# A change to a kernel

A Trainium2 kernel in raw Bass. Each change is traced through the code before it is run; then its result is given, and at the end why.

## The inputs

From the reference program:

~~~python
D_MODEL = 1024
BATCH = 1
SEQ = 512
DEPTH = 1
POOL_WINDOWS = (2, 4, 8, 16)
POOL_GROUPS = len(POOL_WINDOWS)
POOL_GROUP_DIM = D_MODEL // 16
POOL_WIDTH = POOL_GROUPS * POOL_GROUP_DIM
ATTN_PATTERNS = ((128, 1), (512, 4), (2048, 16))
N_ATTN_GROUPS = len(ATTN_PATTERNS)
HEAD_DIM = 64
HEADS_PER_GROUP = 4
N_ATTN_HEADS = N_ATTN_GROUPS * HEADS_PER_GROUP
ATTN_WIDTH = N_ATTN_HEADS * HEAD_DIM
ATTN_OUT_WIDTH = HEADS_PER_GROUP * HEAD_DIM
ROPE_THETA = 10000.0
BLOCK = 128
N_BRANCHES = 2
IN_WIDTH = POOL_WIDTH + 3 * ATTN_WIDTH + N_BRANCHES * D_MODEL
D_FF = ((8 * D_MODEL // 3 + 255) // 256) * 256
N_MOD = 9
EPS = 1e-6
DEPTH_2 = 2
N_MIXERS = 2
N_CONV_LAYERS = (DEPTH_2 + N_MIXERS - 1) // N_MIXERS
N_ATTN_LAYERS = DEPTH_2 // N_MIXERS
CONV_WIDTH = 3
N_HEADS = 16
KV_LATENT = 128
N_IDX_HEADS = 8
IDX_DIM = 64
TOPK_MAX = 256
Q_BLOCK = 128
ATTN_IN_WIDTH = N_HEADS * KV_LATENT + KV_LATENT + N_IDX_HEADS * IDX_DIM + IDX_DIM + N_IDX_HEADS
N_BUCKETS = 32
def setup_inputs(seed=0):
    out = dict(first_inputs(seed))
    for name, value in second_inputs(seed + 1).items():
        if name != "x":
            out[name + "_2"] = value
    return out
def setup_inputs(seed=0):
    import zlib
    import numpy as np
    out = dict(_drawn_inputs(seed))
    spreads = {}
    factors = {'g_norm_ffn1': 4.297,
     'g_norm_mix': 4.205,
     'pool_scale': 2.729,
     'g_norm_ffn2': 4.483,
     'kv_norm_g_2': 8.0,
     'kidx_ln_g_2': 8.0,
     'kidx_ln_b_2': 8.0,
     'router_bg_2': 6.78,
     'router_be_2': 8.0}
    for name, (base, spread) in spreads.items():
        noise = np.random.default_rng([zlib.crc32(name.encode()), seed]).standard_normal(out[name].shape)
        drawn = base * np.exp(spread * noise) if base else spread * noise
        out[name] = __import__('jax').numpy.asarray(drawn.astype(out[name].dtype))
    for name, factor in factors.items():
        out[name] = (out[name] * factor).astype(out[name].dtype)
    return out
~~~

## The kernel

This version passes the check below. Parts that the changes do not touch are left out, as marked.

~~~python
from contextlib import ExitStack
import numpy as np
import concourse.bass as bass
from concourse import mybir
F32 = mybir.dt.float32
I32 = mybir.dt.int32
U32 = mybir.dt.uint32
F32R = mybir.dt.float32r
ALU = mybir.AluOpType
ACT = mybir.ActivationFunctionType
AXX = mybir.AxisListType.X
P = 128
SEQ = 512
D = 1024
KT = D // P
TT = SEQ // P
# ... lines 17 to 41 left out
QUADS = EXPERTS // QUAD
# ... lines 43 to 46 left out
ADA_FIRST = 8
ADA_FFN = 32
ADA_ALL = 36
ADA_STEPS = KT + 1
MIX = 22
PC = {}
# ... lines 53 to 55 left out
    PC[_name] = _at
    _at += _n
N_PARAM = _at
CC = {}
# ... lines 60 to 65 left out
N_KEEP = CC["rot"]
def constants():
# ... lines 68 to 90 left out
    for tile in range(2):
        for half in range(2):
            w = 2 ** (1 + 2 * tile + half)
            at = CC["recip"] + tile * SEQ
# ... lines 95 to 103 left out
class Steps:
    def __init__(self, eng, sem):
        self.eng, self.sem, self.n = eng, sem, 0
    def did(self, ins):
        self.n += 1
        ins.then_inc(self.sem, 1)
    def wait(self):
        self.eng.wait_ge(self.sem, self.n)
def build(nc, A, out):
    with ExitStack() as ctx:
# ... lines 114 to 116 left out
        def sem(name):
            if name not in _sems:
                _sems[name] = ctx.enter_context(nc.semaphore(name))
            return _sems[name]
        H = sb("H", [P, KT, SEQ])
        HT = H[:].rearrange("p k s -> p (k s)").rearrange("p (t d) -> p t d", t=TT)
        with nc.sbuf_tensor("U", [P, KT, SEQ], F32) as U:
# ... lines 124 to 127 left out
        keep = sb("keep", [P, N_KEEP])
        par = sb("par", [P, N_PARAM])
        mod = sb("mod", [P, 72])
        gains = sb("gains", [P, 24])
        gates = sb("gates", [P, 24])
        csil = sb("csil", [P, KT])
# ... lines 134 to 138 left out
        ones = sb("ones", [P, P])
# ... lines 140 to 148 left out
        with nc.sbuf_tensor("arena", [P, 28544], F32) as arena, nc.sbuf_tensor("ring", [P, RING, CHUNK], F32) as ring:
# ... lines 150 to 152 left out
        bank = [ctx.enter_context(nc.psum_tensor(f"bank{i}", [P, 512], F32)) for i in range(8)]
        ident = keep[:, CC["ident"]:CC["ident"] + P]
        causal = keep[:, CC["causal"]:CC["causal"] + P]
        before = keep[:, CC["before"]:CC["before"] + P]
        counting = keep[:, CC["count"]:CC["count"] + 2 * MAX_TURNS]
        lane = keep[:, CC["lane"]:CC["lane"] + P]
        invf = keep[:, CC["invf"]:CC["invf"] + 1]
        def area(at, *shape):
            n = int(np.prod(shape))
            assert at + n <= 28544, (at, shape)
            v = arena[:, at:at + n]
            if len(shape) == 2:
                v = v.rearrange("p (a b) -> p a b", a=shape[0])
            if len(shape) == 3:
                v = v.rearrange("p (a b c) -> p a b c", a=shape[0], b=shape[1])
            return v
        def rounded(at, a, b):
            assert at + a * b <= 28544
            return parts[:, at:at + a * b].rearrange("p (a b) -> p a b", a=a)
        def col(name, i=0):
            return par[:, PC[name] + i:PC[name] + i + 1]
        spread = nc.dram_tensor("bias_spread", [P, HEADS2, 640], F32, kind="Internal").ap()
        scratch = nc.dram_tensor("bias_rows", [HEADS2, 640], F32, kind="Internal").ap()
        lnrows = nc.dram_tensor("ln_rows", [8, D], F32, kind="Internal").ap()
# ... lines 177 to 182 stand in the diff
        UM = (ring_low[:, 4:6].rearrange("p r c -> p (r c)").rearrange("p (k s) -> p k s", k=KT),
              SEL[:].rearrange("p t d -> p (t d)").rearrange("p (k s) -> p k s", k=KT))
        UQ = (ring_low[:, 0:2].rearrange("p r c -> p (r c)").rearrange("p (k s) -> p k s", k=KT), UM[1])
        WHM = rounded(14432, 3, CHUNK)
        WHG = rounded(20576, 1, CHUNK)
# ... lines 188 to 213 left out
        LROW = area(28160, P)
# ... lines 215 to 268 left out
        ROW2 = area(27440, D)
# ... lines 270 to 279 left out
            return (bank[2 * t % 4], bank[2 * t % 4 + 1]) if j == 1 else (bank[t], bank[4 + t])
        def ln_col(j, which, k):
            return col(("ln1_", "ln2_")[j % 2] + which, 8 * (j // 2) + k)
        def tall(w, c0, n):
            return w[:, c0:c0 + n].rearrange("(k p) n -> p k n", p=P)
        def flat(w, k0, nk, c0, n):
# ... lines 286 to 292 stand in the diff
        first = {}
        def outs(stream, name, w, kts):
            first[name] = len(stream)
            n = 0
            for half in range(2):
                for k0 in range(0, kts, 4):
                    n += 1
# ... lines 300 to 314 stand in the diff
            for c in range(FT // 2):
# ... lines 316 to 322 stand in the diff
        mix_at, ada_mix = {}, {}
        for c, n in [(7, 4)] + [(c, 6 + 2 * c) for c in range(7)] + [(8, MIX), (9, MIX)]\
                + [(10 + g, MIX + 2 + 2 * g) for g in range(8)]:
            mix_at[c] = len(stream_a)
            stream_a.append((tall(A["w_in"], 256 * c, 256), KT, 256, "mix_tile", n))
            if 2 <= c < 2 + ADA_ALL - ADA_FFN:
                ada_mix[ADA_FFN + c - 2] = len(stream_a)
                ada_chunks(1)
        first["branch"] = len(stream_a)
        stream_a.append((flat(A["w_pool_branch"], 0, 2, 0, 1024), 2, 1024, "merge_ab", 8))
        stream_a.append((flat(A["w_attn_branch"], 0, 2, 0, 1024), 2, 1024, "merge_ab", 8))
        outs(stream_a, "mix_out", A["w_out"], KT)
        ffn_stream(1)
        first["conv"] = len(stream_a)
        for j in range(4):
            for which, at in enumerate((1024, 2048, 0)):
                stream_a.append((tall(A["conv_w_in"], at + 256 * j, 256), KT, 256,
                                 ("conv_c", "conv_h", "conv_b")[which], 2 * j + 2))
        outs(stream_a, "conv_out", A["conv_w_out"], KT)
        first["dsa"] = 0
        for n, c in enumerate((8, 9, 10)):
            stream_b.append((tall(A["attn_w_in"], 256 * c, 256 if c < 10 else 200), KT, 256 if c < 10 else 200,
                             ("qi_mm", "qi_mm", "kv_mm")[n], (1, 3, 2)[n]))
        for c in range(8):
            stream_b.append((tall(A["attn_w_in"], 256 * c, 256), KT, 256, "dsa_q", 2 * c + 2))
# ... lines 348 to 353 stand in the diff
                return (n - first["mix"]) % 4
            if n < first["branch"]:
                return 2 + (n - mix_at[10]) % 2
            if n < first["ffn1"]:
                return (2, 0, 3, 1, 4, 5)[n - first["branch"]]
            return (n - first["ffn1"]) % RING
        def slot_b(n):
            if n < 3:
                return n
            return 4 - n % 2 if n < first["dsa_out"] else (n - first["dsa_out"]) % RING
        slots = {"a": [slot_a(n) for n in range(len(stream_a))], "b": [slot_b(n) for n in range(len(stream_b))]}
        held, loads = [None] * RING, [0] * RING
        freed, count, last_use = {"a": [], "b": []}, {"a": [], "b": []}, {}
        for which in "ab":
            for n, slot in enumerate(slots[which]):
                if which == "a" and n == first["branch"]:
                    held[0], held[1], held[4], held[5] = [("mix_tile", MIX + v) for v in (14, 16, 16, 16)]
                if which == "b" and n == first["dsa_out"]:
                    held[0], held[1], held[2], held[5] = [("dsa_q", v) for v in (16, 16, 16, 14)]
                freed[which].append(held[slot])
                held[slot] = streams[which][n][3:]
                loads[slot] += 1
                count[which].append(loads[slot])
            last_use[which] = list(held)
        splits, split_at = [], {}
        for name, which, ns in [
                ("ffn0", "a", [ffn_at(0, c) + w for c in range(FT // 2) for w in range(2)]),
                ("ffn0_out", "a", range(first["ffn0_out"], first["ffn0_out"] + 12)),
                ("mix", "a", [mix_at[c] for c in (0, 1, 2, 3, 4, 5, 6, 8, 9)]),
                ("gates", "a", [mix_at[10 + g] for g in range(8)]),
                ("mix_out", "a", range(first["mix_out"], first["mix_out"] + 4)),
# ... lines 385 to 392 left out
        tiles_at, n_ = {}, 0
# ... lines 394 to 436 left out
        def chunk(which, n):
            _, nk, cols, _, _ = streams[which][n]
            return wview(slots[which][n], nk, cols)
        def landed(eng, which, n, more=0):
            eng.wait_ge(sem(f"w_{slots[which][n]}"), 16 * count[which][n] + more)
# ... lines 442 to 450 left out
        def _(sp):
# ... lines 452 to 461 left out
            for n in range(len(stream_a)):
                if n == 2:
                    sp.dma_start(xtok, A["x"].rearrange("a (t p) d -> p (a t) d", p=P)).then_inc(sem("x_in"), 16)
# ... lines 465 to 468 left out
            for layer in range(2):
                used = last_use["ab"[layer]]
# ... lines 471 to 478 left out
                sp.wait_ge(sem("t_low"), tiles_at[name] + (2 * HEADS2 if layer else KT))
# ... lines 480 to 508 left out
        def _(pool):
# ... lines 510 to 514 left out
            pool.dma_start(posi, A["positions"][0].partition_broadcast(P)).then_inc(sem("rows"), 16)
            pool.wait_ge(sem("ffn_a"), 2)
            for l in range(2):
# ... lines 518 to 521 left out
                pool.dma_start(rbias[:, l, 0:GROUPS], A["router_bg"][l].partition_broadcast(P)).then_inc(sem("rows"), 16)
                pool.dma_start(rbias[:, l, GROUPS:72], A["router_be"][l].partition_broadcast(P)).then_inc(sem("rows"), 16)
            pool.dma_start(kvg[:], A["kv_norm_g"][0].partition_broadcast(P)).then_inc(sem("rows"), 16)
            pool.dma_start(lng[:], A["kidx_ln_g"][0].partition_broadcast(P)).then_inc(sem("rows"), 16)
            pool.dma_start(lnb[:], A["kidx_ln_b"][0].partition_broadcast(P)).then_inc(sem("rows"), 16)
            pool.wait_ge(sem("side_out"), 1)
            pool.dma_start(lnrows.rearrange("v (k p) -> (v k) p", p=P), LROW[0:64]).then_inc(sem("ln_vectors"), 16)
# ... lines 529 to 532 left out
            for name, dst in (("rot", rotm), ("mod4", mod4)):
                pool.dma_start(dst, A["consts"][:, CC[name]:CC[name] + P]).then_inc(mixc, 16)
# ... lines 535 to 539 left out
            st.wait()
            for g in range(4):
                r = 64 * (g % 2)
                pool.dma_start(wpool[r:r + 64, g // 2, r:r + 64], A["w_pool"][g]).then_inc(sem("wpool"), 16)
# ... lines 544 to 548 left out
            st.wait()
            N = slice(16, 528)
            st.did(pool.tensor_tensor(PS2[:, :, N], PB[:, :, N], PB[:, :, 15:527], ALU.add))
            st.wait()
            st.did(pool.tensor_tensor(PS4[:, :, N], PS2[:, :, N], PS2[:, :, 14:526], ALU.add))
            st.wait()
            st.did(pool.tensor_tensor(PD[0:64, 0], PS2[0:64, 0, N], PRC[0:64, 0], ALU.mult))
            st.wait()
            st.did(pool.tensor_tensor(PD[64:P, 0], PS4[64:P, 0, N], PRC[64:P, 0], ALU.mult))
            st.wait()
            st.did(pool.tensor_tensor(PS2[:, 1, N], PS4[:, 1, N], PS4[:, 1, 12:524], ALU.add))
            st.wait()
            st.did(pool.tensor_tensor(PD[0:64, 1], PS2[0:64, 1, N], PRC[0:64, 1], ALU.mult))
            st.wait()
            st.did(pool.tensor_tensor(PS4[64:P, 1, N], PS2[64:P, 1, N], PS2[64:P, 1, 8:520], ALU.add))
            st.wait()
            st.did(pool.tensor_tensor(PD[64:P, 1], PS4[64:P, 1, N], PRC[64:P, 1], ALU.mult))
            st.wait()
            pool.tensor_tensor(PD, PD, PB[:, :, N], ALU.subtract).then_inc(sem("pool_d"), 1)
            for layer in range(2):
# ... lines 569 to 576 left out
                for t in range(TT):
                    if t == 0:
                        st.wait()
                    pool.tensor_tensor(HT[:, t], HT[:, t], ROWS[:, 1], ALU.add).then_inc(sem("resid"), 1)
                if layer == 0:
# ... lines 582 to 585 left out
                    pool.dma_start(RB[0:BUCKETS], A["rel_bias"]).then_inc(sem("bias_dma"), 16)
# ... lines 587 to 597 left out
                    st.wait()
# ... lines 599 to 603 left out
        def _(act):
            st = Steps(act, sem("act_step"))
            A_ = nc.scalar.activation
            act.dma_start(par[:], A["params"]).then_inc(sem("par"), 16)
            act.dma_start(keep[:], A["consts"][:, 0:N_KEEP]).then_inc(sem("keep"), 16)
            def evac(dst, src, s):
                A_(dst, src, ACT.Copy).then_inc(sem(s), 1)
            act.wait_ge(sem("par"), 16)
            A_(csil[:], par[:, PC["c"]:PC["c"] + KT], ACT.Silu).then_inc(sem("csil"), 1)
            act.wait_ge(sem("x_in"), 16)
# ... lines 614 to 616 left out
            for k in range(KT):
                act.wait_ge(sem("x_tp"), k + 1)
                evac(H[:, k], bank[k % 4][:], "x_h")
            def weights_high(i, j=None, more=0):
                which, n = splits[i]
                landed(act, which, n, more)
                if i >= WBUF and high_free(i):
                    s, v = high_free(i)
                    act.wait_ge(sem(s), v if j is None else j)
                buf, nk, cols = high(i)
                A_(buf, ring[:, slots[which][n], 0:nk * cols], ACT.Copy).then_inc(sem("w_high"), 1)
            def tile_high(dst, src):
                A_(dst, src, ACT.Copy).then_inc(sem("t_high"), 1)
            def out_high(name, kts, rhs, dst, ready, norm_no=None):
                n = 2 * -(-kts // 4)
                for q in range(n):
# ... lines 633 to 646 left out
                    if q == n // 2 + 1 and norm_no is not None:
                        squares(norm_no, range(4))
            def squares(i, tiles):
                for k in tiles:
                    act.wait_ge(sem("h"), 8 * (i - 1) + k + 1)
                    A_(U[:, k], H[:, k], ACT.Square).then_inc(sem("squares"), 1)
            def norm(i, shift, split=False):
                if i == 0:
                    act.wait_ge(sem("pool_step"), 4)
                    st.wait()
                A_(small[:, 56:57], epsc[:, 0:1], ACT.Sqrt)
                if i:
                    squares(i, range(4, KT))
                    act.wait_ge(sem("sumsq"), i)
                A_(small[:, 48:52], bank[0][:, 0:4] if i else small[:, 60:64], ACT.Sqrt, scale=1.0 / D,
                   bias=epsc[:, 0:1]).then_inc(sem("root"), 1)
                if i == 0:
                    weights_high(0)
# ... lines 665 to 670 stand in the diff
                        A_(UP[0][:, k], U[:, k], ACT.Identity, bias=shift(k)).then_inc(sem("t_high"), 1)
                        continue
                    A_(U[:, k], U[:, k], ACT.Identity, bias=shift(k)).then_inc(sem("u"), 1)
                    if k:
                        act.wait_ge(sem("u"), k)
                        tile_high(UM[0][:, k - 1], U[:, k - 1])
                if i == 1:
                    act.wait_ge(sem("u"), KT)
                    tile_high(UM[0][:, KT - 1], U[:, KT - 1])
            def ffn(i):
                a, silu, base, s0 = sem("ffn_a"), sem("ffn_silu"), FT * i, split_at[f"ffn{i}"]
                def tile(j, r):
                    act.wait_ge(a, j + (base + 1))
                    dst = G[:, j] if isinstance(j, int) else G[:, bass.ds(j, 1)].rearrange("p a s -> p (a s)")
# ... lines 685 to 689 left out
                with act.Fori(0, 3) as it:
                    for r in range(3):
                        more = it * (16 if i else 32)
                        weights_high(s0 + 4 + 2 * r, it * 6 + (base + 2 * r + 2), more)
                        for s in range(2):
                            tile(it * 6 + (2 + 2 * r + s), s)
                        weights_high(s0 + 5 + 2 * r, it * 6 + (base + 2 * r + 4), more)
# ... lines 697 to 730 left out
            def moe(l):
                A_(BEFORE, before, ACT.Copy).then_inc(sem("moe_ge"), 1)
                A_(ONES, ones[:], ACT.Copy).then_inc(sem("moe_ge"), 1)
# ... lines 734 to 757 left out
                def turned(i):
                    for p in range(2):
                        act.wait_ge(sem("turn_tp"), i * 2 + (p + 1))
                        evac(HM[:, p], bank[p][:, 256:384], "turn_ht")
# ... lines 762 to 778 left out
                rows_low(i0)
                one_turn(i0, True)
                act.wait_ge(sem("moe_plan"), l + 1)
                n = last_turn(act, l)
                with act.Fori(i0 + 1, n) as i:
                    one_turn(i, True)
# ... lines 785 to 791 stand in the diff
            A_(sinT, TB[:, 0], ACT.Sin).then_inc(sem("tables"), 1)
            A_(cosT, TB[:, 1], ACT.Sin).then_inc(sem("tables"), 1)
            weights_high(split_at["mix"] + 1)
            weights_high(split_at["mix"] + 2)
            for m in range(MIX):
                act.wait_ge(sem("mix_tile"), m + 1)
                src = bank[m % 4][:]
                if m < 4:
                    evac(V[:, 0, m], src[:, 0:256], "mix_evac")
                elif m < 6:
                    evac(PB[:, m - 4, 16:528], src, "mix_evac")
                elif m < 12:
                    act.wait_ge(sem("tables"), 2)
                    evac(Q[:, m - 6], src, "mix_evac")
                elif m < 18:
                    evac(K[:, m - 12], src, "mix_evac")
                else:
                    evac(V[:, 1:3, m - 18], src.rearrange("p (g n) -> p g n", g=2), "mix_evac")
# ... lines 810 to 861 left out
            def residual(g):
                act.wait_ge(sem("side_tp"), g + 2)
# ... lines 864 to 911 left out
            for i in range(len(units) + 3):
# ... lines 913 to 923 left out
                if i >= 3:
                    u = i - 3
                    n = (units[u][0] + 1) * P
                    if u % 2 == 0:
                        act.wait_ge(sem("att_tp"), ATT["tp"] + u + 1)
# ... lines 929 to 934 left out
            act.wait_ge(sem("att_tp"), ATT["tp"] + 64)
# ... lines 936 to 941 left out
        def _(dve):
            st = Steps(dve, sem("dve_step"))
            TSc, STT, TTn = nc.vector.tensor_scalar, nc.vector.scalar_tensor_tensor, nc.vector.tensor_tensor
            def seq(ins):
                st.did(ins)
                st.wait()
            dve.wait_ge(sem("par"), 16)
            dve.wait_ge(sem("csil"), 1)
            def ada(n, a, r, more=0, buf=AC):
                landed(dve, "a", n, more)
                if not isinstance(a, int) or a >= ADA_FIRST:
                    dve.wait_ge(sem("ada_mm"), a - 1)
                elif a >= 4:
                    dve.wait_ge(sem("ada_mm"), a - 3)
                w = chunk("a", n)
                for k in range(KT):
                    acc = buf[:, r % 2, k % 2]
                    if k < 2:
                        i = TSc(acc, w[:, k], csil[:, k:k + 1], None, ALU.mult)
                    else:
                        if k % 2 == 0:
                            dve.wait_ge(sem("ada_step"), steps_before(a) + k)
                        i = STT(out=acc, in0=w[:, k], scalar=csil[:, k:k + 1], in1=acc, op0=ALU.mult, op1=ALU.add)
                    i.then_inc(sem("ada_step"), 1)
                dve.wait_ge(sem("ada_step"), steps_before(a) + KT)
                TTn(buf[:, r % 2, 0], buf[:, r % 2, 0], buf[:, r % 2, 1], ALU.add).then_inc(sem("ada_step"), 1)
            def ada_mod(a, r, at=4):
                dve.wait_ge(sem("ada_mm"), a + 1)
                if isinstance(a, int):
                    dst, b = mod[:, 2 * a:2 * a + 2], par[:, PC["b_ada"] + 2 * a:PC["b_ada"] + 2 * a + 2]
                else:
                    dst, b = mod[:, bass.ds(a * 2, 2)], par[:, bass.ds(a * 2 + PC["b_ada"], 2)]
                TTn(dst, bank[at + r % 2][:, 0:2 * P:P], b, ALU.add).then_inc(sem("ada_mod"), 1)
# ... lines 975 to 982 left out
            def weights_low(i, j=None):
                dve.wait_ge(sem("w_high"), (i if j is None else j) + 1)
                n = slots[splits[i][0]][splits[i][1]]
                buf, nk, cols = high(i)
                TTn(ring_low[:, n, 0:nk * cols], ring[:, n, 0:nk * cols], buf.bitcast(F32), ALU.subtract)\
                    .then_inc(sem("w_low"), 1)
            def tile_low(m, pair, at, src):
                dve.wait_ge(sem("t_high"), m + 1)
                TTn(pair[1][:, at], src, pair[0][:, at].bitcast(F32), ALU.subtract).then_inc(sem("t_low"), 1)
            def out_low(name, kts, rhs, pair, first_half, presum=None, idle=None, half_at=None):
                n = 2 * -(-kts // 4)
                m = tiles_at[name]
                for q in range(n):
# ... lines 996 to 1007 left out
                    if presum is not None and q == min(n // 2 + 2, n - 1):
                        dve.wait_ge(sem("squares"), 8 * presum - 4)
                        st.did(TTn(U[:, 0], U[:, 0], U[:, 1], ALU.add))
                        st.did(TTn(U[:, 2], U[:, 2], U[:, 3], ALU.add))
                        st.wait()
                        TTn(U[:, 0], U[:, 0], U[:, 2], ALU.add).then_inc(sem("presum"), 1)
            def roots(i):
                dve.wait_ge(sem("root"), i + 1)
                seq(nc.vector.reciprocal(small[:, 52:56], small[:, 48:52]))
# ... lines 1017 to 1024 stand in the diff
                    high_part = UP[0][:, k].bitcast(F32)
                    if shift is None:
                        i = TTn(UP[1][:, k], U[:, k], high_part, ALU.subtract)
                    else:
                        i = STT(out=UP[1][:, k], in0=U[:, k], scalar=shift(k), in1=high_part,
                                op0=ALU.add, op1=ALU.subtract)
                    i.then_inc(sem("t_low"), 1)
                for k in range(KT):
                    STT(out=U[:, k], in0=H[:, k], scalar=gain(k), in1=bank[6][:],
                        op0=ALU.mult, op1=ALU.mult).then_inc(sem("normed"), 1)
                    if parts_of and k:
                        rest(k - 1)
                if parts_of:
                    rest(KT - 1)
            def ffn(i):
                b, g, silu, base, s0 = sem("ffn_b"), sem("ffn_g"), sem("ffn_silu"), FT * i, split_at[f"ffn{i}"]
                def tile(j, r):
                    dve.wait_ge(silu, j + (base + 1))
                    dve.wait_ge(b, j + (base + 1))
                    dst = G[:, j] if isinstance(j, int) else G[:, bass.ds(j, 1)].rearrange("p a s -> p (a s)")
                    TTn(dst, bank[2 * (r % 2) + 1][:], dst, ALU.mult).then_inc(g, 1)
                def some_ada(c, it, which):
# ... lines 1047 to 1053 stand in the diff
                    now = None if it is None else it * 6
                    n = 3 if c in (0, 10) else 2
                    for s in range(2):
                        if i == 0:
                            some_ada(c, it, range(1, n) if s else range(1))
                        if s_next[s] is not None:
                            weights_low(s_next[s], None if it is None else it * 6 + s_next[s])
                        j = 2 * c + s
                        tile(j if it is None else it * 6 + j, s)
                pair(0, None, (s0 + 2, s0 + 3))
                with dve.Fori(0, 3) as it:
                    for r in range(3):
                        pair(1 + r, it, (s0 + 4 + 2 * r, s0 + 5 + 2 * r))
                pair(10, None, (s0 + 22, None))
                if i == 0:
                    ada_mod(ADA_FFN - 1, ADA_FFN - 1)
                    dve.wait_ge(sem("ada_mod"), ADA_FFN)
# ... lines 1071 to 1074 left out
                    st.wait()
                out_low(f"ffn{i}_out", FT, lambda k: G[:, k], UP,
                        lambda: gated_add(f"ffn{i}_out", 6, 16 * i, 0), 1 + 2 * i, None if i else angles)
            def bank_ready(name, n, half, d):
                if half and d < 3:
                    dve.wait_ge(sem("out_bank"), 3 * OUTS.index(name) + d + 1)
                else:
                    dve.wait_ge(sem(name + "_used"), n * (half + 1))
            def gated_add(name, n, gate, half):
# ... lines 1084 to 1088 left out
            def deep_add(j, t, half, src):
                n = 4 * j + (4 + t if half else t) + 1
                h = HT[:, t, 512 * half:512 * half + 512]
                STT(out=h, in0=h, scalar=ALPHA, in1=src, op0=ALU.mult, op1=ALU.add).then_inc(sem("ht"), 1)
                dve.wait_ge(sem("ht"), n)
                st.did(nc.vector.bn_stats(BNS[:, t, 6 * half:6 * half + 6], h))
            def moments(j, t):
                st.wait()
                nc.vector.bn_aggr(MV[:, t], BNS[:, t]).then_inc(sem("mv"), 1)
            def normal(j, t):
                dve.wait_ge(sem("sd"), 4 * j + t + 1)
                seq(nc.vector.reciprocal(RS[:, t:t + 1], SD[:, t:t + 1]))
                TSc(HT[:, t], HT[:, t], MV[:, t, 0:1], RS[:, t:t + 1], ALU.subtract, ALU.mult).then_inc(sem("xn"), 1)
# ... lines 1102 to 1113 left out
            def token_rest(j, t):
                dve.wait_ge(sem("xt"), 2 * j + t + 1)
                TTn(XTL[:, :, P * t:P * t + P], HT[:, t].rearrange("p (k a) -> p k a", k=KT),
                    XTH[:, t].rearrange("p (k a) -> p k a", k=KT).bitcast(F32), ALU.subtract).then_inc(sem("xt_low"), 1)
# ... lines 1118 to 1136 left out
            def angles():
# ... lines 1138 to 1143 left out
                seq(TSc(k1, k1, big, None, ALU.subtract))
                c1 = 6.28125
                c2 = float(np.float32(np.round((2 * np.pi - c1) * 2 ** 22) / 2 ** 22))
                c3 = float(2 * np.pi - c1 - c2)
                for c in (c1, c2, c3):
                    seq(STT(out=ang, in0=k1, scalar=-c, in1=ang, op0=ALU.mult, op1=ALU.add))
                top = 3.1415925
                seq(TSc(k1, ang, float(np.pi / 2), None, ALU.add))
                seq(TSc(turn, k1, float(np.pi), float(-2 * np.pi), ALU.is_gt, ALU.mult))
# ... lines 1153 to 1173 stand in the diff
            weights_low(split_at["mix"])
            for k in range(KT):
                if k < KT - 1:
                    dve.wait_ge(sem("v_mm"), k + 1)
                else:
                    dve.wait_ge(sem("mix_tile"), 4)
                tile_low(tiles_at["mix"] + k, UM, k, U[:, k])
# ... lines 1181 to 1183 left out
            for r in range(12):
# ... lines 1185 to 1188 left out
                if r % 2 == 0 and r // 2 <= ADA_ALL - ADA_FFN:
                    a = ADA_FFN + r // 2
                    if a < ADA_ALL:
                        ada(ada_mix[a], a, a, buf=AC_MIX)
                    if a > ADA_FFN:
                        ada_mod(a - 1, a - 1, 6)
# ... lines 1195 to 1198 left out
                st.wait()
                TTn(t, RT[:, 0], RT[:, 1], ALU.add).then_inc(sem("rope"), 1)
                dve.wait_ge(sem("rope"), r + 1)
            dve.wait_ge(sem("ada_mod"), ADA_ALL)
            modulated_gates(2)
            st.wait()
            dve.wait_ge(sem("pool_d"), 1)
            dve.wait_ge(sem("yp"), 2)
            def masked(p):
# ... lines 1208 to 1221 left out
                for s in range(2):
                    u = 2 * p + s
                    st.wait()
# ... lines 1225 to 1248 left out
            for d in range(KT):
# ... lines 1250 to 1254 left out
                st.wait()
# ... lines 1256 to 1273 left out
            st.wait()
# ... lines 1275 to 1296 left out
            dve.wait_ge(sem("side_out"), 9)
            deep_out("conv_out", 2, 0, 0)
            layer_norm(0, lambda t: deep_out("conv_out", 2, 0, 1, (t,)))
            def moe(l):
# ... lines 1301 to 1328 left out
                st.wait()
# ... lines 1330 to 1344 left out
                TTn(dif, best2, best1, ALU.subtract).then_inc(sem("moe_m"), 1)
# ... lines 1346 to 1359 left out
                def picked(i, now):
                    for j in range(2):
                        TTn(EQ[:, j], lanes4, over_lanes(now[:, 4 * j:4 * j + 4]), ALU.is_equal).then_inc(made, 1)
# ... lines 1363 to 1382 left out
                st.wait()
# ... lines 1384 to 1403 left out
                st.wait()
# ... lines 1405 to 1414 left out
                def next_picks(i):
                    dve.wait_ge(sem("turn_oht"), i)
                    b = BASE[:, i:i + 1] if isinstance(i, int) else BASE[:, bass.ds(i, 1)]
                    TSc(NOW, PICK, b, None, ALU.subtract).then_inc(sem("turn_now"), 1)
# ... lines 1419 to 1424 left out
                def rest(i):
                    for h in range(2):
                        dve.wait_ge(sem("turn_yh"), i * 2 + (h + 1))
                        STT(out=YL[:, h], in0=bank[4 + h][:], scalar=WL, in1=YH[:, h].bitcast(F32),
                            op0=ALU.mult, op1=ALU.subtract).then_inc(sem("turn_yl"), 1)
# ... lines 1430 to 1479 left out
            st.wait()
# ... lines 1481 to 1488 left out
            st.wait()
            for t in range(TT):
                st.did(nc.vector.tensor_reduce(DS[:, 200 + t:201 + t], KI[:, t, 0:64], AXX, ALU.add))
            st.wait()
# ... lines 1493 to 1495 left out
            st.wait()
# ... lines 1497 to 1509 left out
            st.wait()
            for t in range(TT):
                st.did(TTn(KI[:, t, 64:128], KI[:, t, 0:64], lnb[:], ALU.add))
            st.wait()
# ... lines 1514 to 1533 left out
            st.wait()
            for r in range(TOPK // 8):
# ... lines 1536 to 1540 left out
                st.wait()
# ... lines 1542 to 1544 left out
                st.wait()
            TSc(CAUSAL[:, 0], causal, -1.0, None, ALU.mult).then_inc(sem("mask"), 1)
            nc.vector.tensor_copy(IDENT[:, 0], ident).then_inc(sem("mask"), 1)
# ... lines 1548 to 1553 left out
            for i in range(len(units) + 8):
                if i < len(units):
# ... lines 1556 to 1558 left out
                    dve.wait_ge(sem("att_mm"), ATT["mm"] + i + 1)
                    if i >= 4:
                        dve.wait_ge(sem("att_tp"), ATT["tp"] + i - 3)
# ... lines 1562 to 1567 left out
                if i >= 3 and i % 2 == 0 and i - 3 < len(units):
                    u = i - 3
                    n = (units[u][0] + 1) * P
                    dve.wait_ge(sem("att_tp"), ATT["tp"] + u + 1)
# ... lines 1572 to 1575 left out
                for g in given_at(i - 1):
# ... lines 1577 to 1580 left out
                    if g == 14:
                        for k in range(4):
                            tile_low(tiles_at["dsa_out"] + k, UP, out_slot("dsa_out", 0) + k, Q2[:, k])
# ... lines 1584 to 1586 left out
            out_low("dsa_out", HEADS2, lambda k: Q2[:, k], UP, lambda: deep_out("dsa_out", 4, 2, 0), half_at=6)
# ... lines 1588 to 1590 left out
        def _(pe):
            mm, tp = nc.tensor.matmul, nc.tensor.transpose
            pe.wait_ge(sem("pool_step"), 1)
            def ada(a, r, at=4, buf=AC, half=None):
                pe.wait_ge(sem("ada_step"), steps_before(a) + ADA_STEPS)
                if not isinstance(a, int) or a >= 2:
                    pe.wait_ge(sem("ada_mod"), a - 1)
                for j in range(2):
# ... lines 1599 to 1614 stand in the diff
                    x = mm(bank[0][:, t:t + 1], U[:, k, P * t:P * t + P], ones[:, 0:1],
                           start=(first_ and t == 0), stop=(k == KT - 1 and t == TT - 1))
                if k == KT - 1:
                    x.then_inc(sem("sumsq"), 1)
            def rstd(i):
                for t in range(TT):
                    pe.wait_ge(sem("diag"), TT * i + t + 1)
                    x = mm(bank[6][:, P * t:P * t + P], ones[:], diag[:, t], start=True, stop=True)
                x.then_inc(sem("rstd"), 1)
            def norm(i):
                for k in range(5, KT):
# ... lines 1626 to 1646 stand in the diff
                           start=first_ and n == 0, stop=last_ and n == 2)
                return i
            def ffn(i):
                a, b, g, base, s0 = sem("ffn_a"), sem("ffn_b"), sem("ffn_g"), FT * i, split_at[f"ffn{i}"]
                def pair(c, r, it):
                    for s in range(2):
                        if it is not None or r > 0:
                            pe.wait_ge(g, c * 2 + (base + s - 1))
                        if s == 0 and it is None and r == 0:
                            pe.wait_ge(sem("w_low"), s0 + 2)
                        if it is None and r == s == 0:
                            for k in range(KT):
                                pe.wait_ge(sem("t_low"), tiles_at[f"ffn{i}"] + k + 1)
                                for which, sm in enumerate((a, b)):
                                    x = passes(bank[which][:], both(s0 + which), (k, slice(0, P)),
                                               (UP[0][:, k], UP[1][:, k]), k == 0, k == KT - 1)
                                    if k == KT - 1:
                                        x.then_inc(sm, 1)
                        for which, sm in enumerate((a, b)) if it is not None or r + s else ():
# ... lines 1666 to 1668 left out
                            for k in range(KT):
                                x = passes(bank[2 * s + which][:], w, (k, slice(P * s, P * s + P)),
                                           (UP[0][:, k], UP[1][:, k]), k == 0, k == KT - 1)
                            x.then_inc(sm, 1)
                        if i == 0:
                            for a_ in (ada_of(r)[1:] if s else ada_of(r)[:1]):
                                ada(a_ if it is None else it * 6 + a_, a_)
# ... lines 1676 to 1681 left out
                if i == 0:
                    pe.wait_ge(sem("ada_mod"), ADA_FFN)
                outproj(f"ffn{i}_out", FT, UP, 1 + 2 * i)
            def outproj(name, kts, x, norm_no=None):
                i, t = split_at[name], tiles_at[name]
                n = -(-kts // 4)
                def product(half, c, k, d):
                    q = half * n + c
                    at = 4 * (q % 2) + k - 4 * c
                    return passes(bank[4 * half + d][:], both(i + q), (k - 4 * c, slice(P * d, P * d + P)),
                                  (x[0][:, at], x[1][:, at]), k == 0, k == kts - 1)
                for half in range(2):
                    for c in range(n):
                        tiles = range(4 * c, min(4 * c + 4, kts))
                        pe.wait_ge(sem("w_low"), i + half * n + c + 1)
                        if half == 0 or c < n - 1:
                            for k in tiles:
                                pe.wait_ge(sem("t_low"), t + k + (half * kts if kts > KT else 0) + 1)
# ... lines 1700 to 1705 left out
                        pe.wait_ge(sem("t_low"), t + kts + (kts if kts > KT else 0))
# ... lines 1707 to 1715 left out
            def token_output(name, kts, x, turn, logits):
                i, tl, n = split_at[name], tiles_at[name], kts // 4
                def product(half, c, k, t):
                    q = half * n + c
                    at = out_slot(name, q) + k - 4 * c
# ... lines 1721 to 1725 left out
                def ready(half, c):
                    pe.wait_ge(sem("w_low"), i + half * n + c + 1)
                    pe.wait_ge(sem("t_low"), tl + 4 * c + 4 + (kts if half and kts > KT else 0))
# ... lines 1729 to 1769 left out
            def rot(r):
# ... lines 1771 to 1776 left out
                mm(bank[4 + r % 2][:], rotm, src, start=True, stop=True).then_inc(sem("rot"), 1)
# ... lines 1778 to 1787 left out
            for m in range(4, MIX):
                pe.wait_ge(sem("mix_evac"), m - 3)
                if m < 18:
                    c, j = (m - 4) // 2, m % 2
                    pe.wait_ge(sem("w_low"), split_at["mix"] + c + 1)
                    for k in range(KT):
                        if m == 4:
                            pe.wait_ge(sem("t_low"), tiles_at["mix"] + k + 1)
# ... lines 1796 to 1813 left out
            for k in range(2):
                mm(bank[6 + k][:], wpool[:, k], PD[:, k], start=True, stop=True).then_inc(sem("yp_mm"), 1)
            def scores(p):
                hp, c = p // CLASSES, p % CLASSES
                pe.wait_ge(sem("att_s"), 2 * p)
                for g in range(3):
                    for s in range(2):
                        R = slice(64 * s, 64 * s + 64)
# ... lines 1822 to 1885 left out
            def residual(g):
                pe.wait_ge(sem("normed"), 32)
                if g >= 2:
                    pe.wait_ge(sem("side_out"), g)
                for k in range(4):
                    x = tp(bank[6 + g % 2][:, P * k:P * k + P], U[:, 4 * (g % 2) + k, P * (g // 2):P * (g // 2) + P], ident)
                x.then_inc(sem("side_tp"), 1)
            for j in range(4):
                for s in range(2):
# ... lines 1895 to 1898 left out
                    if d == 0:
                        pe.wait_ge(sem("w_low"), split_at["conv"] + 2)
                        for k in range(KT):
                            pe.wait_ge(sem("t_low"), tiles_at["conv"] + k + 1)
# ... lines 1903 to 1917 left out
            pe.wait_ge(sem("side_out"), 9)
            pe.wait_ge(sem("rows"), 16 * 12)
            token_output("conv_out", KT, UP, lambda t: turn_tokens(0, t), lambda t: logits_of(0, t))
            def moe(l):
# ... lines 1922 to 1967 left out
                def turn(i):
                    for p in range(2):
                        pe.wait_ge(sem("turn_h"), i * 2 + (p + 1))
                        tp(bank[p][:, 256:384], HB[:, p], ident).then_inc(sem("turn_tp"), 1)
# ... lines 1972 to 2013 left out
                landed = 16 * (QUADS * l + 1)
# ... lines 2015 to 2019 left out
                landed = 16 * QUADS * (l + 1)
# ... lines 2021 to 2055 left out
            qi(1, chunk("b", 1), 0).then_inc(sem("qi_mm"), 1)
            qi(2, chunk("b", 1), P).then_inc(sem("qi_mm"), 1)
# ... lines 2058 to 2069 left out
            for j in range(2):
                for k in range(KT):
                    pe.wait_ge(sem("t_high"), tiles_at["dsa_q"] + k + 1)
                    for n in range(2):
                        mm(query_bank(j)[:], w[n][:, k, P * j:P * j + P], UQ[0][:, k], start=(k == n == 0), stop=False)
            for j in range(2):
                for k in range(KT):
                    pe.wait_ge(sem("t_low"), tiles_at["dsa_q"] + k + 1)
# ... lines 2078 to 2091 left out
            for qb in range(1, TT):
                for h in range(IDX_HEADS):
# ... lines 2094 to 2097 left out
                    R = slice(64 * (h % 2), 64 * (h % 2) + 64)
# ... lines 2099 to 2159 left out
def kernel(**inputs):
# ... lines 2161 to 2165 left out
    arrays, A = {}, {}
    def give(name, a):
        a = _np.ascontiguousarray(a)
        arrays[f"in_{name}"] = a
        A[name] = nc.dram_tensor(f"in_{name}", a.shape, _mybir.dt.from_np(a.dtype), kind="ExternalInput").ap()
# ... lines 2171 to 2183 left out
~~~

## The check

Each version is built for the chip and then run in the instruction-level simulator with its race detector on. The run must end, and the outputs must be finite and agree with the reference within bounds. A version can fail by a data race, a semaphore race, a deadlock, NaN or inf, wrong values, a read of memory that it has not written, or a refusal by the build. The simulator fills memory that was never written with NaN and refuses most reads of bytes that still belong to an earlier tile.

## Change 1, to the kernel above

~~~diff
--- before.py
+++ after.py
@@ -177,6 +177,8 @@
         xtok = area(0, TT, D)
         G = area(0, FT, SEQ)
         AC = area(11264, 2, 2, 256)
+        AROW = area(11264, 2, 512)
+        CZ = area(8192, KT, 32)
         UP = (rounded(12288, KT, SEQ), rounded(16384, KT, SEQ))
         UP_MIX = (rounded(4096, KT, SEQ), rounded(9728, KT, SEQ))
         WHI = rounded(20480, WBUF, CHUNK)
@@ -286,7 +288,7 @@
             return w[k0 * P:(k0 + nk) * P, c0:c0 + n].rearrange("(k p) n -> p k n", p=P)
         stream_a, stream_b = [], []
         def ffn_at(i, c):
-            return first[f"ffn{i}"] + (2 * c if i else (0 if c == 0 else 5 + 4 * (c - 1)))
+            return first[f"ffn{i}"] + (2 * c if i else (0 if c == 0 else 7 + 4 * (c - 1)))
         def ada_of(c):
             a = ADA_FIRST + (0 if c == 0 else 3 + 2 * (c - 1))
             return list(range(a, a + (3 if c in (0, 10) else 2)))
@@ -300,15 +302,18 @@
                     nk = min(4, kts - k0)
                     stream.append((flat(w, k0, nk, 512 * half, 512), nk, 512, name + "_used", n))
         first["ada"] = 0
+        ada_first = (0, 1, 2, 3, 4, 5, 8, 9)
         def ada_chunks(n):
             for _ in range(n):
                 a = first["ada"]
-                used = ("ada_mm", a + 1) if a < ADA_FIRST and a % 2 else ("ada_step", steps_before(a) + 8)
-                stream_a.append((tall(A["w_ada"], 256 * a, 256), KT, 256, *used))
+                if a < ADA_FIRST:
+                    stream_a.append((flat(A["w_ada"], 2 * (a % 4), 2, D * (1 - a // 4), D), 2, D, "ada_mm", a + 1))
+                else:
+                    stream_a.append((tall(A["w_ada"], 256 * a, 256), KT, 256, "ada_step", steps_before(a) + 8))
                 first["ada"] += 1
         def steps_before(a):
-            return ADA_STEPS * (a // 2) if isinstance(a, int) and a < ADA_FIRST else a * ADA_STEPS - ADA_STEPS * (ADA_FIRST // 2)
-        ada_chunks(ADA_FIRST)
+            return a * ADA_STEPS - ADA_STEPS * ADA_FIRST
+        ada_chunks(ADA_FIRST - 2)
         def ffn_stream(i):
             first[f"ffn{i}"] = len(stream_a)
             w = A[f"w_ffn{i + 1}_in"]
@@ -316,7 +321,7 @@
                 stream_a.append((tall(w, 256 * c, 256), KT, 256, "ffn_a", FT * i + 2 * c + 2))
                 stream_a.append((tall(w, FF + 256 * c, 256), KT, 256, "ffn_b", FT * i + 2 * c + 2))
                 if i == 0:
-                    ada_chunks(3 if c in (0, 10) else 2)
+                    ada_chunks(5 if c == 0 else 3 if c == 10 else 2)
             outs(stream_a, f"ffn{i}_out", A[f"w_ffn{i + 1}_out"], FT)
         ffn_stream(0)
         first["mix"] = len(stream_a)
@@ -348,6 +353,8 @@
         outs(stream_b, "dsa_out", A["attn_w_out"], HEADS2)
         streams = {"a": stream_a, "b": stream_b}
         def slot_a(n):
+            if 6 <= n < 10:
+                return (2, 3, 0, 1)[n - 6]
             if n < first["mix"]:
                 return n % RING
             if n < mix_at[10]:
@@ -665,6 +672,8 @@
                     weights_high(1)
                 if i == 1:
                     weights_high(split_at["mix"])
+                if i == 0:
+                    act.wait_ge(sem("ada_mod"), ADA_FIRST)
                 for k in range(KT):
                     act.wait_ge(sem("normed"), 8 * i + k + 1)
                     if split:
@@ -785,7 +794,7 @@
                 one_turn(n, False)
             norm(0, lambda k: mod[:, k:k + 1], True)
             act.wait_ge(sem("side_tp"), 1)
-            evac(LROW[0:64], bank[7][0:64, 0:P], "side_out")
+            evac(LROW[0:64], bank[7][0:64, 64:64 + P], "side_out")
             ffn(0)
             norm(1, lambda k: mod[:, 24 + k:25 + k])
             act.wait_ge(sem("angles"), 1)
@@ -1017,8 +1026,7 @@
                 for t in range(TT):
                     TSc(diag[:, t], ident, small[:, 52 + t:53 + t], None, ALU.mult).then_inc(sem("diag"), 1)
             def norm(i, gain, parts_of=None, shift=None):
-                if i:
-                    roots(i)
+                roots(i)
                 dve.wait_ge(sem("rstd"), i + 1)
                 def rest(k):
                     dve.wait_ge(sem("t_high"), tiles_at[parts_of] + k + 1)
@@ -1047,7 +1055,7 @@
                     for m in which:
                         a = ada_of(c)[m]
                         now = a if it is None else it * 6 + a
-                        ada(ffn_at(0, c) + 2 + m, now, a, 0 if it is None else it * 32)
+                        ada(ffn_at(0, c) + (2 if c else 4) + m, now, a, 0 if it is None else it * 32)
                         if a > ADA_FIRST:
                             ada_mod(now - 1, a - 1)
                 def pair(c, it, s_next):
@@ -1153,21 +1161,37 @@
                 seq(TTn(k1, k1, turn, ALU.add))
                 seq(TSc(k1, k1, top, -top, ALU.min, ALU.max))
                 TSc(ang, ang, top, -top, ALU.min, ALU.max).then_inc(sem("angles"), 1)
-            for a in range(0, ADA_FIRST, 2):
-                ada(a, a, a // 2)
-                for done in (a - 2, a - 1) if a else ():
-                    ada_mod(done, done)
-                if a == 4:
-                    dve.wait_ge(sem("keep"), 16)
-                    roots(0)
-            for done in (ADA_FIRST - 2, ADA_FIRST - 1):
-                ada_mod(done, done)
-            dve.wait_ge(sem("ada_mod"), ADA_FIRST)
+            st.did(nc.vector.memset(CZ, 0.0))
+            st.wait()
+            nc.vector.tensor_copy(CZ[:, :, 0:1], csil[:].unsqueeze(2)).then_inc(sem("ada_cz"), 1)
+            def vector(v):
+                dve.wait_ge(sem("ada_mm"), 4 * v + 4)
+                if v:
+                    dve.wait_ge(sem("ada_mod"), 4)
+                for h in range(2):
+                    nc.vector.tensor_copy(AROW[:, h], bank[4 + h][:]).then_inc(sem("ada_row"), 1)
+                dve.wait_ge(sem("ada_sum"), v + 1)
+                c = KT * (1 - v)
+                TTn(mod[:, c:c + KT], bank[7][:, 16 * v:16 * v + KT], par[:, PC["b_ada"] + c:PC["b_ada"] + c + KT], ALU.add)\
+                    .then_inc(sem("ada_mod"), 4)
+            dve.wait_ge(sem("keep"), 16)
+            roots(0)
+            vector(0)
+            dve.wait_ge(sem("ada_mod"), 4)
             modulated_gains(0)
+            dve.wait_ge(sem("rstd"), 1)
             st.wait()
+            for k in range(KT):
+                STT(out=U[:, k], in0=H[:, k], scalar=gains[:, k:k + 1], in1=bank[6][:],
+                    op0=ALU.mult, op1=ALU.mult).then_inc(sem("normed"), 1)
             weights_low(0)
             weights_low(1)
-            norm(0, lambda k: gains[:, k:k + 1], "ffn0", lambda k: mod[:, k:k + 1])
+            vector(1)
+            dve.wait_ge(sem("ada_mod"), ADA_FIRST)
+            for k in range(KT):
+                dve.wait_ge(sem("t_high"), tiles_at["ffn0"] + k + 1)
+                STT(out=UP[1][:, k], in0=U[:, k], scalar=mod[:, k:k + 1], in1=UP[0][:, k].bitcast(F32),
+                    op0=ALU.add, op1=ALU.subtract).then_inc(sem("t_low"), 1)
             ffn(0)
             gated_add("ffn0_out", 6, 0, 1)
             norm(1, lambda k: gains[:, 8 + k:9 + k])
@@ -1599,16 +1623,24 @@
                     x = mm(bank[at + r % 2][:, P * j:P * j + P], buf[:, (r if half is None else half) % 2, 0, P * j:P * j + P],
                            ones[:], start=True, stop=True)
                 x.then_inc(sem("ada_mm"), 1)
-            def ada_columns(a):
-                landed(pe, "a", a)
-                if a >= 2:
-                    pe.wait_ge(sem("ada_mod"), a - 1)
-                w = chunk("a", a)
-                for j in range(2):
-                    for k in range(KT):
-                        x = mm(bank[4 + a % 2][:, P * j:P * j + 1], w[:, k, P * j:P * j + P], csil[:, k:k + 1],
-                               start=(k == 0), stop=(k == KT - 1))
+            def ada_rows(a):
+                landed(pe, "a", ada_first[a])
+                if a == 4:
+                    pe.wait_ge(sem("ada_row"), 2)
+                w = chunk("a", ada_first[a])
+                for half in range(2):
+                    for k in range(2):
+                        at = 32 * ((2 * half + 2 * a + k) % 4)
+                        x = mm(bank[4 + half][at:at + 32, :], CZ[:, 2 * (a % 4) + k], w[:, k, 512 * half:512 * half + 512],
+                               start=(a % 4 < 2), stop=(a % 4 > 1))
                 x.then_inc(sem("ada_mm"), 1)
+            def ada_sums(v):
+                for half in range(2):
+                    pe.wait_ge(sem("ada_row"), 2 * v + half + 1)
+                    for q in range(4):
+                        c = 16 * v + 4 * half + q
+                        x = mm(bank[7][:, c:c + 1], AROW[:, half, P * q:P * q + P], ones[:, 0:1], start=True, stop=True)
+                x.then_inc(sem("ada_sum"), 1)
             def sums(i, k, first_, ready, n):
                 pe.wait_ge(sem(ready), n)
                 for t in range(TT):
@@ -1626,21 +1658,25 @@
                     sums(i, k, k == 0, "squares", 8 * (i - 1) + k + 1)
                 rstd(i)
             pe.wait_ge(sem("csil"), 1)
-            for a in range(0, ADA_FIRST, 2):
-                ada(a, a, half=a // 2)
-                ada_columns(a + 1)
-                if a == 2:
-                    pe.wait_ge(sem("x_in"), 16)
-                    pe.wait_ge(sem("keep"), 16)
-                    for k in range(KT):
-                        if k >= 4:
-                            pe.wait_ge(sem("x_h"), k - 3)
-                        for t in range(TT):
-                            i = tp(bank[k % 4][:, P * t:P * t + P], xtok[:, t, P * k:P * k + P], ident)
-                        i.then_inc(sem("x_tp"), 1)
-                if a == 4:
-                    rstd(0)
-                    tp(bank[7][0:64, 0:P], par[:, PC["ln1_g"]:PC["ln1_g"] + 64], ident).then_inc(sem("side_tp"), 1)
+            pe.wait_ge(sem("ada_cz"), 1)
+            ada_rows(0)
+            ada_rows(1)
+            pe.wait_ge(sem("x_in"), 16)
+            pe.wait_ge(sem("keep"), 16)
+            for k in range(KT):
+                if k >= 4:
+                    pe.wait_ge(sem("x_h"), k - 3)
+                for t in range(TT):
+                    i = tp(bank[k % 4][:, P * t:P * t + P], xtok[:, t, P * k:P * k + P], ident)
+                i.then_inc(sem("x_tp"), 1)
+            ada_rows(2)
+            ada_rows(3)
+            rstd(0)
+            tp(bank[7][0:64, 64:64 + P], par[:, PC["ln1_g"]:PC["ln1_g"] + 64], ident).then_inc(sem("side_tp"), 1)
+            ada_sums(0)
+            for a in range(4, ADA_FIRST):
+                ada_rows(a)
+            ada_sums(1)
             def passes(o, w, cols, x, first_, last_):
                 for n, (a, b) in enumerate(((w[0], x[0]), (w[0], x[1]), (w[1], x[0]))):
                     i = mm(o, a[:, cols[0], cols[1]], b,
~~~

### Trace

1. Hunks in order.
- Buffers: `AROW` takes arena 11264..12287, the same words as `AC`. `CZ` takes 8192..8447, inside `G`.
- `ffn_at(0, c)` becomes 7 + 4(c-1) past the start.
- The first eight ada chunks become 2×1024 row blocks freed by `ada_mm`. `steps_before` subtracts 72. Six chunks go before ffn0 and five after its first pair.
- `slot_a` maps n = 6..9 to slots 2, 3, 0, 1.
- ACT waits `ada_mod` 8 and reads `bank[7]` columns 64..191.
- DVE: `norm` always calls `roots`. The ada offset is 4 for c = 0. The first ada loop gives way to `CZ`, `vector` and an opened-out norm 0.
- PE: `ada_rows` (banks 4, 5) and `ada_sums` (bank 7) replace `ada_columns`, with new semaphores `ada_cz`, `ada_row`, `ada_sum`.

2. Stream indices. a = 0..5 sit at n = 0..5. `first["ffn0"]` = 6, so the first pair is n = 6, 7, and a = 6..10 sit at 8..12. `ada_first` ends in 8, 9, which agrees. `ffn_at(0,1)` = 13, and c = 2 gives 17. For c = 0, `ffn_at + 4 + m` = 10, 11, 12 for a = 8, 9, 10. From n = 10 on, indices equal the old ones, so the loop's `it * 32` still fits.

3. Slots, with RING = 6 (`last_use` and slot numbers 0..5). Slot 0 holds n = 0, 8, 12; slot 1 holds 1, 9, 13; slot 2 holds 2, 6, 14; slot 3 holds 3, 7, 15; slot 4 holds 4, 10; slot 5 holds 5, 11. The releases are n=6: `ada_mm` 3; 7: 4; 8: 1; 9: 2; 10: 5; 11: 6; 12: 7; 13: 8; 14: `ffn_a` 2. `ada_rows(a)` increments `ada_mm` to a+1 after its last read, so each release names the right reader. Is a `w_0` wait ambiguous? n = 8 is issued after `ada_mm` 1, and n = 12 after `ada_mm` 7, which follows the wait for 32. Each wait has one meaning.

4. Arithmetic of `ada_rows`. In bank 4, a = 0 writes partitions 0 and 32, a = 1 writes 64 and 96, a = 2 goes back to 0 and 32, a = 3 to 64 and 96. Bank 5 has the halves swapped. Each quadrant gets one `start=True` and one `start=False`. Does one start wipe another group's bits? The Trainium skill's PSUM page limits the clear to bank × written quadrants, and every output is exactly one quadrant, so the open groups are independent. For a = 4..7 the pattern repeats with fresh starts. Each output covers 32 rows, because `CZ[:, k]` has 32 columns, 31 of them zero. The 128 rows that DVE reads are therefore all written.

5. Contraction: `flat(..., 2 * (a % 4), 2, ...)` loads k-tiles 2(a%4) and the next, matched with `CZ[:, 2 * (a % 4) + k]`. Columns start at 1024 for a < 4 and at 0 afterwards. `vector(0)` writes `mod[:, 8:16]` and `vector(1)` writes `mod[:, 0:8]`. The sum at column 16v + 4·half + q reduces element 512·half + 128·q + p, so k = 4·half + q. Values are right.

6. Operands. Stationary is [128, 32] and moving is [128, 512], both fp32; output is one 2 KiB bank row at start partition 0, 32, 64 or 96, which is a legal column tile. DVE copies PSUM to SBUF, and `TTn` has only one PSUM input. `csil[:].unsqueeze(2)` is [P, 8, 1], as is `CZ[:, :, 0:1]`; the method itself is not shown elsewhere. `.then_inc(sem("ada_mod"), 4)` is a compute increment of 4, where the Trainium skill's overview gives compute increments as 1. No printed builder check rejects 4, so this stays a risk rather than a finding.

7. Banks 4 and 5 between PE and DVE. `vector(0)` waits `ada_mm` 4. PE next touches these banks in `ada_rows(4)`, after `ada_row` 2. `vector(1)` waits `ada_mm` 8, and the later `ada(8)` waits `ada_mod` 7, met only at 8. That follows both copies.

8. Bank 7. Can `ada_sums(1)` collide with DVE's read in `vector(0)`? It waits `ada_row` 3, incremented after DVE passes `ada_mod` 4, which that read itself raises. Can it collide with ACT's evacuation of columns 64..191? That evacuation stands after `norm(0, ...)`, where ACT waits `ada_mod` 8, beyond `ada_sum` 2. The transpose precedes `ada_sums(0)`, and its columns are disjoint from 0..23.

9. `AROW` reuse: `vector(1)` rewrites it after `ada_sum` 1, which counts PE's last read. `AC` is first written by `ada(8)`, after DVE waited `ada_sum` 2. `CZ` is read by PE until `ada_rows(7)`. G's tile 16 is written by ACT only after a later `ffn_a`, issued by the same PE after those reads. `xtok` ends at 4096 and `UP` starts at 12288. The location of `posi` and of ACT's early scratch is left out.

10. Deadlock search. PE needs `ada_cz`, which DVE gives before any root wait. PE then runs rows 0, 1, the transposes, and rows 2, 3 without DVE. ACT evacuates and raises `root`; `roots(0)` gives `diag`; `rstd(0)` runs; `vector(0)` has `ada_mm` 4. DVE's `weights_low(0)` needs ACT's `weights_high(0)`, placed before ACT's new wait, and chunk n = 6 needs only `ada_mm` 3. `weights_high(1)` also stands before the new wait. `ada_rows(6)` needs n = 8, behind n = 6, 7 in SP's order, whose conditions are already met. No cycle.

11. Norm 0. The removed waits were `ada_mod` and the old `norm` path. `modulated_gains(0)` follows `ada_mod` 4, and gains are read after `st.wait()`. H is ready through `root`, as ACT queues its evacuations ahead of that instruction, and bank 6 through `rstd` 1. The DVE rest reads `U[:, k]` after `t_high`, which ACT raises after waiting `normed`, closing the same-engine read-after-write. `mod[:, 0:8]` is guarded by `ada_mod` 8 on both engines. Later calls of `norm` have i ≥ 1, so the unconditional `roots(i)` changes nothing for them.

12. Counters: after the prologue `ada_mm` = 8, `ada_mod` = 8, `ada_step` = 0. `steps_before(8)` = 0, so PE waits 9 and DVE's inner waits start at 2. Chunk n = 10 is on slot 4 with count 2, wait 32. The loop's a = 11 gives 27 steps, after three finished adas. Consistent.

13. Weighing: no printed line gives a race, a cycle or a wrong sum. The riskiest new access is bank 7, shared by sums, transpose and two readers; it is closed by `dve.wait_ge(sem("ada_mod"), 4)` and ACT's wait for `ADA_FIRST`. What remains is builder acceptance of the 4-increment and of `unsqueeze`, and unseen arena tenants near 8192. The forecast is a pass.

Verdict before the run: it passes the check (chance of passing: 80 in 100).

### Result

The version passed the check.

## Why change 1 passed

A near version failed with a data race:

~~~text
PsumBankConflict: PSUM bank conflict (core 0): PE WRITE(bank7) and the earlier PE WRITE(bank7) both use PSUM bank 7, partitions 0-31, and nothing orders them: the earlier instruction is PE instruction #57 and engine PE is only synchronized with PE instructions through #48. PSUM collision: two Tensor Engine matmuls from different row tiles (stationary operands at SBUF partitions 0 and 64, tiling mode 64x128) write the same PSUM bank quadrant (partitions 0-127 and 0-127) without ordering. The PE array runs different row tiles of one tiling mode concurrently; on trn2 this is NRT error 1004 (PSUM_COLLISION) at 4 or more fp32 columns per matmul and silently wrong sums at 1-2 columns.
[cut]
~~~

From that version to this one:

~~~diff
--- before.py
+++ after.py
@@ -178,6 +178,6 @@
         G = area(0, FT, SEQ)
         AC = area(11264, 2, 2, 256)
-        AROW = area(11264, 512)
-        CZ = area(11776, KT, 32)
+        AROW = area(11264, 2, 512)
+        CZ = area(8192, KT, 32)
         UP = (rounded(12288, KT, SEQ), rounded(16384, KT, SEQ))
         UP_MIX = (rounded(4096, KT, SEQ), rounded(9728, KT, SEQ))
@@ -1170,6 +1170,5 @@
                     dve.wait_ge(sem("ada_mod"), 4)
                 for h in range(2):
-                    nc.vector.tensor_copy(AROW[64 * h:64 * h + 64], bank[4 + h][64 * h:64 * h + 64, :])\
-                        .then_inc(sem("ada_row"), 1)
+                    nc.vector.tensor_copy(AROW[:, h], bank[4 + h][:]).then_inc(sem("ada_row"), 1)
                 dve.wait_ge(sem("ada_sum"), v + 1)
                 c = KT * (1 - v)
@@ -1632,15 +1631,14 @@
                 for half in range(2):
                     for k in range(2):
-                        at = 32 * (2 * half + k)
+                        at = 32 * ((2 * half + 2 * a + k) % 4)
                         x = mm(bank[4 + half][at:at + 32, :], CZ[:, 2 * (a % 4) + k], w[:, k, 512 * half:512 * half + 512],
-                               start=(a % 4 == 0), stop=(a % 4 == 3))
+                               start=(a % 4 < 2), stop=(a % 4 > 1))
                 x.then_inc(sem("ada_mm"), 1)
             def ada_sums(v):
                 for half in range(2):
                     pe.wait_ge(sem("ada_row"), 2 * v + half + 1)
-                    R = slice(64 * half, 64 * half + 64)
                     for q in range(4):
                         c = 16 * v + 4 * half + q
-                        x = mm(bank[7][:, c:c + 1], AROW[R, P * q:P * q + P], ones[R, 0:1], start=True, stop=True)
+                        x = mm(bank[7][:, c:c + 1], AROW[:, half, P * q:P * q + P], ones[:, 0:1], start=True, stop=True)
                 x.then_inc(sem("ada_sum"), 1)
             def sums(i, k, first_, ready, n):
~~~

The weak place is `bank[7]` within PE itself. In `ada_sums(0)`, columns 0..3 of the bank come from `half` = 0 and columns 4..7 from `half` = 1 (16..19 and 20..23 in `ada_sums(1)`), and no PE wait on the earlier matmuls lies between them.

The near version packed the halves into `AROW[R, ...]` with `R = slice(64 * half, 64 * half + 64)`. Its stationary operands therefore started at partitions 0 and 64, in two row tiles. All outputs cover partitions 0-127 of bank 7. The message names this pattern: row tiles 0 and 64, mode 64x128, bank 7, unordered. The numbers in the message fit `half` 0 and `half` 1 of `ada_sums(0)`. Counting matmuls and transposes from 1, the four calls of `ada_rows` and the 32 transposes of x end at #48, `rstd(0)` takes #49 to #52, the `par` transpose is #53, and `half` 0 of `ada_sums(0)` is #54 to #57. The earlier write #57 is thus the last sum of `half` 0, and #48 is the last matmul that PE knows complete through `ada_row`. The wait on `ada_row` shows that DVE has copied the row, not that PE's earlier sums have finished.

This version reads `AROW[:, half, P * q:P * q + P]` against `ones[:, 0:1]`. Every sum starts at partition 0 and contracts all 128 partitions, so no second row tile exists. The rotation `at = 32 * ((2 * half + 2 * a + k) % 4)` fills all 128 rows of banks 4 and 5, which makes the full-height copy a read of written data. Its four positions are column tiles on different partitions.

The rule comes from the message. The Trainium skill's PSUM page agrees: different column tiles may share a bank, different row tiles may not at the same time.

On a chip. No chip run of this version is shown, and a pass in the simulator leaves that open.

The trace in hindsight. The forecast was right. Step 4 did the most: it showed that each quadrant of banks 4 and 5 gets one start and one accumulation and that all 128 rows are written. Step 13 picked bank 7 but closed only the cross-engine orders from step 8. No step asked whether PE's own sums use different row tiles, which is the risk the near run exposes. The pass settles, for the build and simulator only, step 6's doubts about the increment of 4 and `unsqueeze`, and the unseen arena tenants that step 9 left open and step 13 placed near 8192.

To carry over. When matmuls into one PSUM bank take operands from part of the partitions, compare the operands' start partitions: different row tiles of one tiling mode writing the same bank quadrant need an order between them, even on the one PE queue and for disjoint columns.
